# A change to a kernel

A Trainium2 kernel in Tile. Each change is traced through the code before it is run; then its result is given, and at the end why.

## The inputs

From the reference program:

~~~python
D_MODEL = 1024
BATCH = 1
SEQ = 2048
DEPTH = 1
HEAD_DIM = 64
N_ATTN_HEADS = 12
ATTN_WIDTH = N_ATTN_HEADS * HEAD_DIM
N_FOURIER_GROUPS = 4
FOURIER_GROUP_DIM = 64
FOURIER_WIDTH = N_FOURIER_GROUPS * FOURIER_GROUP_DIM
MIX_WIDTH = ATTN_WIDTH + FOURIER_WIDTH
IN_PROJ_WIDTH = 3 * ATTN_WIDTH + FOURIER_WIDTH
DILATED_PATTERNS = ((128, 1), (512, 4), (2048, 16))
N_REL_BUCKETS = 32
REL_MAX_DISTANCE = 1024
D_FF = 2816
CONV_WIDTH = 3
EPS = 1e-6
NEG_INF = -1e30
kernel_name = "hymba_dilated_fnet_convglu_block"
_first_inputs = setup_inputs
_narrow_inputs = setup_inputs
~~~

The reference program's inputs, by name, type and shape:

~~~text
x: float32 [1, 2048, 1024]
norm_mix_gain: float32 [1, 1024]
w_in: float32 [1, 1024, 2560]
attn_out_gain: float32 [1, 768]
rel_bias_table: float32 [32, 12]
fourier_w: float32 [1, 4, 64, 64]
fourier_b: float32 [1, 4, 64]
fourier_out_gain: float32 [1, 256]
w_out: float32 [1, 1024, 1024]
norm_ffn_gain: float32 [1, 1024]
w_gate: float32 [1, 1024, 2816]
w_val: float32 [1, 1024, 2816]
conv_w: float32 [1, 3, 2816]
conv_b: float32 [1, 2816]
w_down: float32 [1, 2816, 1024]
final_norm_gain: float32 [1024]
~~~

## The kernel

This version passes the check below. Parts that the changes do not touch are left out, as marked.

~~~python
import math
from contextlib import ExitStack
import numpy as np
import concourse.bass as bass
import concourse.tile as tile
import concourse.bass_isa as bass_isa
from concourse import mybir
F32 = mybir.dt.float32
F16 = mybir.dt.float16
BF16 = mybir.dt.bfloat16
I32 = mybir.dt.int32
AF = mybir.ActivationFunctionType
OP = mybir.AluOpType
AX = mybir.AxisListType.X
PSUM = bass.MemoryType.PSUM
DRAM = bass.MemoryType.DRAM
S = 2048
D = 1024
NH = 12
HD = 64
NP = NH // 2
KT = D // 128
# ... lines 23 to 25 left out
NF = DFF // 128
# ... lines 27 to 30 left out
RW = HD + 2
# ... lines 32 to 34 left out
def _shape_constants():
# ... lines 36 to 40 left out
    for b, (_, d) in enumerate(BRANCHES):
# ... lines 42 to 50 left out
                hot[bucket[u], b * 384 + u] = 1.0
            else:
                mask[0, b * 384 + u] = NEG
    r = np.arange(16)[:, None, None]
    i = np.arange(128)[None, :, None]
    s2 = np.arange(128)[None, None, :]
    ang = 2 * np.pi * (((r * s2) % 2048) / 2048 + ((s2 * i) % 128) / 128)
    tw = np.stack([np.cos(ang), np.sin(ang)]) * 2.0 ** 14
    hi = tw.astype(np.float16)
    lo = (tw - hi.astype(np.float64)).astype(np.float16)
    dft = np.stack([hi, lo], 0).transpose(3, 2, 1, 0, 4).copy()
    c = np.arange(64)
    a = 2 * np.pi * ((c[:, None] * c[None, :]) % 64) / 64
    ch = np.zeros((2, 128, 128), np.float32)
    for k, m in enumerate((np.cos(a), np.sin(a))):
        ch[k, :64, :64] = m
        ch[k, 64:, 64:] = m
    return {
        "c_hot": hot,
        "c_mask": mask,
        "c_dft": dft,
        "c_chan": ch.transpose(1, 0, 2).copy(),
        "c_eye": np.eye(128, dtype=np.float32),
    }
def sub(ap, off, dims):
    return bass.AP(tensor=ap.tensor, offset=ap.offset + off, ap=dims)
class Block:
    def __init__(self, tc, io, dbg=None, pairs=NP, stop=None):
        self.tc, self.nc, self.io = tc, tc.nc, io
        self.dbg = dbg or {}
# ... lines 81 to 90 stand in the diff
        s = sm.tile([128, n], F32, name=name + "_s")
        nc.vector.tensor_scalar(s.bitcast(I32), p.bitcast(I32), -1, (254 + up) << 23, op0=OP.mult, op1=OP.add)
        inv = sm.tile([128, n], F32, name=name + "_i")
        nc.vector.tensor_scalar(inv, p, 2.0 ** -up, None, op0=OP.mult)
        return s, inv
    def split(self, hi, lo, src, scale):
        nc = self.nc
        nc.scalar.activation(hi, src, AF.Copy, scale=scale)
        nc.vector.scalar_tensor_tensor(lo, src, scale, hi, op0=OP.mult, op1=OP.subtract)
    def split_w(self, hi, lo, src, scale):
        nc = self.nc
        nc.vector.tensor_scalar(src, src, scale, None, op0=OP.mult)
        nc.scalar.activation(hi, src, AF.Copy)
        nc.gpsimd.tensor_tensor(lo, src, hi, op=OP.subtract)
    def rstd(self, ss, dim, name, unit2=None):
        nc, sm = self.nc, self.small
        n = ss.shape[-1]
        v = sm.tile([128, n], F32, name=name + "_v")
        if unit2 is None:
            nc.vector.tensor_scalar(v, ss, 1.0 / dim, EPS, op0=OP.mult, op1=OP.add)
        else:
            nc.vector.tensor_scalar(v, ss, unit2, 1.0 / dim, op0=OP.mult, op1=OP.mult)
            nc.vector.tensor_scalar(v, v, EPS, None, op0=OP.add)
        y = sm.tile([128, n], F32, name=name + "_y")
        nc.scalar.activation(y, v, AF.Sqrt)
        r = sm.tile([128, n], F32, name=name + "_r")
        nc.vector.reciprocal(r, y)
        t = sm.tile([128, n], F32, name=name + "_t")
        nc.vector.tensor_tensor(t, r, v, op=OP.mult)
# ... lines 120 to 123 left out
    def rsqrt(self, r, v, name):
        nc, sm = self.nc, self.small
# ... lines 126 to 130 left out
        for _ in range(3):
# ... lines 132 to 148 left out
    def run(self):
        tc, nc, io = self.tc, self.nc, self.io
        with ExitStack() as ctx:
# ... lines 152 to 154 left out
            with self.pool("smK", 1) as self.small:
# ... lines 156 to 159 left out
            with ExitStack() as mid:
                ec = mid.enter_context
                self.wst = ec(self.pool("wst", 2))
                with self.pool("smA", 3) as self.small:
                    self.mixer()
                if self.stop in ("attn", "mixer"):
                    nc.sync.dma_start(self.out_ap, self.attn_d[:, :self.pairs * 128] if self.stop == "attn" else self.four_d)
                    self.wp.release()
                    return
                self.small = ec(self.pool("smB", 3))
                self.A0 = ec(self.pool("ga", 1)).tile([128, 7, 2, 4, 128], F16, name="A0")
                self.h2T = ec(self.pool("h2", 1)).tile([128, 2, KT, S], F16, name="h2T")
# ... lines 172 to 176 left out
            with self.pool("smD", 3) as self.small:
# ... lines 178 to 182 left out
    def consts(self):
# ... lines 184 to 194 left out
        with self.tc.tile_pool(name="psc", bufs=1, space=PSUM) as ps:
# ... lines 196 to 201 left out
        for j, (a, b) in enumerate(((R_MIX, R_ATT), (R_ATT, R_FOU), (R_FOU, R_FFN), (R_FFN, R_CW))):
            nc.vector.tensor_reduce(gm[:, j:j + 1], vec[:, a:b], axis=AX, op=OP.max, apply_absolute_value=True)
        s, self.gain_inv = self.pow2(gm, 9, "gain", 4)
        self.gs = c.tile([128, 24], F32, name="gs")
        self.ginv = c.tile([128, 4], F32, name="ginv")
        sm = c.tile([128, 4], F32, name="sm")
# ... lines 208 to 215 left out
    def load_w(self, src, col, width, row_w, kts, tag, up=13, split_pool=None, name=None):
        nc = self.nc
        st = self.wst.tile([128, kts, width], F32, name="wst_" + tag)
        nc.sync.dma_start(st, sub(src, col, [[row_w, 128], [128 * row_w, kts], [1, width]]))
        am = self.small.tile([128, 1], F32, name="am_" + tag)
        nc.vector.tensor_reduce(am, st.rearrange("p k n -> p (k n)"), axis=AX, op=OP.max, apply_absolute_value=True)
        s, inv = self.pow2(am, up, "w" + tag)
        w = split_pool.tile([128, 2, kts, width], F16, name=name or "w_" + tag)
        self.split_w(w[:, 0], w[:, 1], st, s[:, 0:1])
        return w, inv
    def to_T(self, rows_of, dst, kt0, kts, gcol, mk, n_t0, n_t):
        nc = self.nc
        for k in range(kts):
            t = mk()
            for j in range(n_t):
                nc.tensor.transpose(t[:, j * 128:(j + 1) * 128], rows_of[j][:, k * 128:(k + 1) * 128], self.eye)
            sl = slice(n_t0 * 128, (n_t0 + n_t) * 128)
            self.split(dst[:, 0, kt0 + k, sl], dst[:, 1, kt0 + k, sl], t[:, :n_t * 128],
                       self.gs[:, gcol + k:gcol + k + 1])
    def mixer(self):
        tc, nc, io = self.tc, self.nc, self.io
        self.v_d = self.dram.tile([S, NP, 2 * VW], F16, name="v_d")
        self.qk, self.al, self.G = {}, {}, None
        self.acc_d = [None] + [self.dram.tile([NP, S, 2 * RW], F32, name=f"acc_d{b}") for b in (1, 2)]
        with ExitStack() as ctx:
            ec = ctx.enter_context
            hT = tc.alloc_tile_pool(name="hT", bufs=1, side="right", reuse_waits="tile")
            self.hT = hT.tile([128, 2, KT, S], F16, name="hT")
            self.qkp = ec(self.pool("qkp", 1))
            with self.pool("pv", 1) as pv, self.pool("fu", 1) as fu, self.pool("psS", 1, PSUM) as self.ps:
                self.mm_bufs, self.fu = 8, fu
                wv = self.load_w(io["w_in"], 2 * AW, 256, IN_W, KT, "v", split_pool=pv)
                with self.pool("xr", 1, side="right") as xr:
                    self.x_chunk(xr, 0)
                    wf, finv = self.load_w(io["w_in"], 3 * AW, FW, IN_W, KT, "v", split_pool=xr, name="wf")
                    self.finv = self.const.tile([128, 1], F32, name="finv")
# ... lines 252 to 260 stand in the diff
                            self.x_chunk(xr, c)
                            self.values(pv, wv, 0, range(2 * c, 2 * c + 2))
                        self.fourier_in(wf, uT, c)
                        if c == 2:
                            self.channel_map(xr)
                        for _ in range(16):
                            next(qk)()
                with self.pool("bv", 1, side="right") as bv:
                    self.bias_vectors(bv)
                with self.pool("fg", 1, side="right") as fg:
                    v1 = self.v_units(pv, 1)
                    self.fourier(fg, uT, self.finv, v1)
                    for u in v1:
                        u()
                    self.out_weights(fg)
# ... lines 276 to 284 stand in the diff
            self.at = ec(self.pool("at", 1))
            self.ps = ec(self.pool("psA", 1, PSUM))
            self.mm_bufs = 2
            self.attention(hT)
    def mmtile(self):
        return self.ps.tile([128, 512], F32, name="mm", bufs=self.mm_bufs)
    def bias_vectors(self, bv):
        nc, io, c = self.nc, self.io, self.const
        if True:
            hot = bv.tile([32, 1152], F32, name="hot")
            nc.scalar.dma_start(hot, io["c_hot"])
            tab = bv.tile([32, NH], F32, name="tab")
            nc.scalar.dma_start(tab, io["rel_bias_table"])
            mk = bv.tile([NH, 1152], F32, name="mk")
            nc.scalar.dma_start(mk, sub(io["c_mask"], 0, [[0, NH], [1, 1152]]))
            out = bv.tile([NH, 1152], F32, name="bvo")
            for j in range(3):
                t = self.mmtile()
                sl = slice(j * 384, (j + 1) * 384)
                nc.tensor.matmul(t[:NH, :384], tab, hot[:, sl], start=True, stop=True)
                nc.vector.tensor_tensor(out[:, sl], t[:NH, :384], mk[:, sl], op=OP.add)
            one = self.dram.tile([NH, 1152], F32, name="bias_1")
            nc.scalar.dma_start(one, out)
            self.bias_1 = one
            self.bias_d = self.dram.tile([NP, 128, 6 * 384], F32, name="bias_d")
            self.spread_bias(0)
    def spread_bias(self, p):
        if p < self.pairs:
            self.dma(self.bias_d[p], sub(self.bias_1, p * 6 * 384, [[0, 128], [1, 6 * 384]]))
    def x_chunk(self, xr, c):
        nc, io = self.nc, self.io
        rows = []
        for j in range(4):
# ... lines 318 to 321 left out
            ss = self.small.tile([128, 1], F32, name="xss")
# ... lines 323 to 326 left out
        self.to_T(rows, self.hT, 0, KT, R_MIX, self.mmtile, 4 * c, 4)
    def v_units(self, pv, j):
        wv = self.load_w(self.io["w_in"], 2 * AW + 256 * j, 256, IN_W, KT, "v", split_pool=pv)
        for t2 in range(S // 256):
            yield lambda t2=t2: self.values(pv, wv, j, range(t2, t2 + 1))
    def values(self, pv, wv, j, t2s):
        nc, io, hT = self.nc, self.io, self.hT
        w, inv = wv
        if j not in self.v_inv:
            iv = self.const.tile([128, 1], F32, name=f"vinv{j}")
            nc.vector.tensor_scalar(iv, inv, self.ginv[:, 0:1], 2.0 ** 19, op0=OP.mult, op1=OP.mult)
            self.v_inv[j] = iv
        for t2 in t2s:
            o = self.mmtile()
            for a in range(2):
                tok = slice((2 * t2 + a) * 128, (2 * t2 + a + 1) * 128)
                for k in range(KT):
                    self.mm3(o[:, a * 256:(a + 1) * 256], hT[:, 0, k, tok], hT[:, 1, k, tok],
                             w[:, 0, k], w[:, 1, k], k == 0, k == KT - 1)
            v = pv.tile([128, 2, 4, VW], F16, name="vrow", bufs=2)
            nc.gpsimd.memset(v[:, :, :, HD:HD + 1], 1.0)
            nc.gpsimd.memset(v[:, :, :, VW - 1:VW], 0.0)
            for a in range(2):
                oa = o[:, a * 256:(a + 1) * 256].rearrange("p (h d) -> p h d", d=HD)
                self.split(v[:, a, :, 0:HD], v[:, a, :, HD + 1:VW - 1], oa, 2.0 ** -19)
            nc.sync.dma_start(sub(self.v_d, t2 * 256 * NP * 2 * VW + j * 4 * VW,
                                  [[NP * 2 * VW, 128], [128 * NP * 2 * VW, 2], [1, 4 * VW]]),
                              v.rearrange("p a h d -> p a (h d)"))
    def qk_load(self, p):
        st = self.wst.tile([128, 2, KT, 128], F32, name="wst_v")
# ... lines 357 to 367 stand in the diff
        t = al[:, 0:1]
        nc.vector.tensor_tensor(t, inv[:, 0:1], inv[:, 1:2], op=OP.mult)
        nc.vector.tensor_scalar(t, t, self.ginv[:, 0:1], 2.0 ** 38 / 8, op0=OP.mult, op1=OP.mult)
        nc.vector.tensor_scalar(t, t, self.ginv[:, 0:1], None, op0=OP.mult)
# ... lines 372 to 383 stand in the diff
        Kd = qp.tile([128, 2, S], F16, name="Kd", bufs=2)
        Kl = qp.tile([128, S], F16, name="Kl", bufs=2)
        self.qk[p] = (Tq, Kd, Kl)
        keep = {}
        def part(c, i, k):
            sl = slice(c * 512, (c + 1) * 512)
            if k == 0:
                keep["o"] = self.mmtile()
            o = keep["o"]
            self.mm3(o, w[:, i, 0, k], w[:, i, 1, k], hT[:, 0, k, sl], hT[:, 1, k, sl], k == 0, k == KT - 1)
            if k < KT - 1:
                return
            hi = qp.tile([128, 512], F16, name="qkh", bufs=2)
            lo = qp.tile([128, 512], F16, name="qkl", bufs=2) if i == 0 else Kl[:, sl]
            self.split(hi, lo, o, 2.0 ** -19)
            a, b = slice(0, 64), slice(64, 128)
            dst = Tq if i == 0 else Kd
            src = lo if i == 0 else hi
            def put():
                self.dma(dst[a, 0, sl], hi[a])
                self.dma(dst[b, 1, sl], hi[b])
                self.dma(dst[b, 0, sl], src[a])
                self.dma(dst[a, 1, sl], src[b])
            self.after(1, put)
        for c in range(S // 512):
            for i in range(2):
                for k in range(KT):
                    yield lambda c=c, i=i, k=k: part(c, i, k)
    def after(self, n, fn):
        if self.G is None:
            fn()
        else:
            self.timers.setdefault(self.G + n, []).append(fn)
    def load_bias(self, p, b):
        w, off = (256, 0) if b < 2 else (128, 64)
        t = self.at.tile([128, 2, w], F32, name=f"bias{b}", bufs=1 + b // 2)
        for h in range(2):
            base, pitch = p * 128 * 6 * 384 + (3 * h + b) * 384 + 127 + off, 6 * 384 - 1
            self.dma(t[:, h], sub(self.bias_d, base, [[pitch, 128], [1, w]]))
        self.bias[p, b] = t
    def scale_bias(self, p, b):
        self.nc.vector.tensor_scalar(self.bias[p, b], self.bias[p, b], self.al[p][:, 2:3], None, op0=OP.mult)
    def v_blocks(self, p, b):
        d = BRANCHES[b][1]
        v = self.vb[p, b] = self.at.tile([128, 16, 2, VW], F16, name="vb", bufs=2)
        n = S // d // 128
        row = NP * 2 * VW
        for r in range(d) if n > 1 else [0]:
            dims = [[d * row, 128], [128 * d * row, n] if n > 1 else [row, 16], [1, 2 * VW]]
            cnt = n if n > 1 else 16
            self.dma(v[:, r * n:r * n + cnt].rearrange("p n h d -> p n (h d)"),
                     sub(self.v_d, p * 2 * VW + r * row, dims))
    def order(self, p):
        return (2, 1, 0) if p + 1 == self.pairs else (0, 1, 2)
    def plan(self, p):
        at = lambda n, fn: self.timers.setdefault(40 * p + n, []).append(fn)
        n = p + 1
        last = n == self.pairs
        if not last:
            at(0, lambda: self.spread_bias(n))
            for b, load, scale in ((0, 18, 32), (2, 22, 33), (1, 34, 46)):
# ... lines 445 to 453 stand in the diff
            if nxt[0] < self.pairs:
                at(g + 4, lambda nxt=nxt: self.v_blocks(*nxt))
            g += 8 if b == 2 else 16
        if p:
            for q4, load, mix in ((0, 3, 8), (1, 4, 13), (2, 14, 18), (3, 19, 23)):
                at(load, lambda q4=q4: self.others(p - 1, q4))
                at(mix, lambda q4=q4: self.mix(p - 1, q4, self.nc.gpsimd, 4))
        if last:
            for q4, load, mix, put in ((0, 27, 31, 3), (1, 28, 35, 3), (2, 32, 39, 3), (3, 36, 43, 0)):
                at(load, lambda q4=q4: self.others(p, q4))
                at(mix, lambda q4=q4, put=put: self.mix(p, q4, self.nc.gpsimd if put else self.nc.vector, put))
# ... lines 465 to 470 stand in the diff
        self.timers, self.pipe, self.R0, self.Ro, self.bias, self.vb = {}, [], {}, {}, {}, {}
        self.v_blocks(0, self.order(0)[0])
        for b in range(3):
            self.load_bias(0, b)
            self.scale_bias(0, b)
        self.G = 0
        for p in range(self.pairs):
            self.plan(p)
            fill = self.qk_units(p + 1) if p + 1 < self.pairs else self.fourier
            count = 0
            for b in self.order(p):
                for R, groups, fin in self.batches(p, b):
# ... lines 483 to 490 stand in the diff
                        if p + 2 == self.pairs and count == 36:
                            assert next(fill, None) is None
                            hT.release()
                            self.wp = tc.alloc_tile_pool(name="wp", bufs=1, side="right", reuse_waits="tile")
                            self.fourier = self.fourier_out()
        us = list(self.fourier)
        for _ in range(4):
            for fn in self.timers.pop(self.G, []):
                fn()
            self.step(None, None, us)
            us = []
            self.G += 1
        assert not self.timers
        self.G = None
        self.in_order(i0)
    def batches(self, p, b):
        at = self.at
        if b == 0:
            for q4 in range(4):
                R = at.tile([128, 4, 2, RW], F32, name="R0", bufs=7)
                groups = []
                for g in range(2):
                    m = 4 * q4 + 2 * g - 1
                    tiles = [(1, 0, m if m >= 0 else "edge"), (1, 0, m + 1)]
                    groups += [(tiles, h, 2 * g, g == 1 and h == 1) for h in range(2)]
                self.R0[p, q4] = R
                yield R, groups, None
        elif b == 1:
            for rho in range(4):
                R = at.tile([128, 4, 2, RW], F32, name="R", bufs=3)
# ... lines 521 to 524 left out
                yield R, groups, lambda R=R, rho=rho: self.rows_dma(R, self.acc_d[1], p * S * 2 * RW, 2 * RW, 4, rho,
                                                                    0, slice(0, 3), 3, out=True)
        else:
            for g in range(4):
                R = at.tile([128, 4, 2, RW], F32, name="R", bufs=3)
                tiles = [(16, 4 * g + j, None) for j in range(4)]
                yield R, [(tiles, h, 0, h == 1) for h in range(2)], lambda R=R, g=g: self.dma(
                    sub(self.acc_d[2], p * S * 2 * RW + 4 * g * 2 * RW, [[16 * 2 * RW, 128], [1, 4 * 2 * RW]]),
                    R.rearrange("p t h r -> p (t h r)"))
    def step(self, stages, fin, units):
        self.pipe.append((stages, fin))
        old = self.pipe[-3][0] if len(self.pipe) > 2 else None
        if old:
            old[2]()
        if stages:
            stages[0]()
        if old:
            old[3]()
        for u in units[:1]:
            u()
        if stages:
            stages[1]()
        if len(self.pipe) > 3:
            st, fin = self.pipe.pop(0)
            if st:
                st[4]()
            if fin:
                fin()
        for u in units[1:]:
            u()
    def others(self, p, q4):
        out = self.Ro[p, q4] = []
        for b in (1, 2):
            o = self.at.tile([128, 4, 2, RW], F32, name=f"Ro{b}", bufs=2)
# ... lines 559 to 565 stand in the diff
            self.after(put, store)
        else:
            store()
    def rows0(self, q4):
        return (0, slice(1, 4), 0) if q4 == 0 else (4 * q4 - 1, slice(0, 4), None)
    def rows_dma(self, R, dst, base, row, d, r, m0, full, edge, out=False, w=None):
        w = w or row
        L = S // d
        parts = [(slice(0, 128), full, [[d * row, 128], [128 * d * row, full.stop - full.start], [1, w]],
                  (64 + 128 * m0) * d + r)]
        if edge is not None:
            e = slice(edge, edge + 1)
            parts += [(slice(0, 64), e, [[d * row, 64], [1, w]], r),
                      (slice(64, 128), e, [[d * row, 64], [1, w]], (L - 64) * d + r)]
        for pp, tt, dims, tok in parts:
            v = R[pp, tt]
            v = v.rearrange("p t h r -> p t (h r)") if len(dims) == 3 else v.rearrange("p t h r -> p (t h r)")
            m = sub(dst, base + tok * row, dims)
            if out:
                self.dma(m, v)
            else:
                self.dma(v, m)
    def group(self, p, h, b, tiles, R, t0):
        nc, at, ps = self.nc, self.at, self.ps
        d = BRANCHES[b][1]
        L = S // d
        nk = L // 128
        hs = slice(h * 64, h * 64 + 64)
        def seq(r, j0, n):
            return slice(r + j0 * d, r + (j0 + n - 1) * d + 1, d)
        plan, o = [], 0
        for (_, r, m) in tiles:
# ... lines 598 to 613 left out
        def scores():
            s_ps = ps.tile([128, 512], F32, name="s", bufs=2)
            for (o, wd, _, pieces) in plan:
                for (pp, qs, ks, _) in pieces:
                    nc.tensor.matmul(s_ps[pp, o:o + wd], Tq[:, h, qs], Kd[:, h, ks], start=True, stop=False)
                    nc.tensor.matmul(s_ps[pp, o:o + wd], Tq[hs, h, qs], Kl[hs, ks], start=False, stop=True)
            s_sb = at.tile([128, 512], F32, name="s_sb", bufs=4)
            for j, (o, wd, bc, _) in enumerate(plan):
                nm = R[:, t0 + j, h, RW - 1:RW]
                nc.vector.tensor_tensor_reduce(s_sb[:, o:o + wd], s_ps[:, o:o + wd], bias[:, h, bc:bc + wd],
                                               alpha[:, 1:2], 3.0e38, OP.add, OP.min, nm)
            keep["p"] = s_sb
        def expo():
            s_sb = keep["p"]
            for j, (o, wd, _, _) in enumerate(plan):
                nm = R[:, t0 + j, h, RW - 1:RW]
                nc.scalar.activation(s_sb[:, o:o + wd], s_sb[:, o:o + wd], AF.Exp, scale=-1.0, bias=nm)
        def turn():
            pt = ps.tile([128, 512], F32, name="pt", bufs=2)
            for o in range(0, tot, 128):
                nc.tensor.transpose(pt[:, o:o + 128], keep["p"][:, o:o + 128], self.eye)
            pT = at.tile([128, 2, 512], F16, name="pT", bufs=2)
            nc.scalar.activation(pT[:, 0, :tot], pt[:, :tot], AF.Copy, scale=2.0 ** 14)
            keep["pt"], keep["pT"] = pt, pT
        def rest():
            pt, pT = keep["pt"], keep["pT"]
            nc.vector.scalar_tensor_tensor(pT[:, 1, :tot], pt[:, :tot], 2.0 ** 14, pT[:, 0, :tot],
                                           op0=OP.mult, op1=OP.subtract)
        def sums():
            pT = keep["pT"]
            for j0 in range(0, len(plan), 2):
                av = ps.tile([128, 512], F32, name="av", bufs=2)
                for j in range(2):
                    o, wd, _, pieces = plan[j0 + j]
                    a = j * (HD + 1)
                    for (pp, _, _, blocks) in pieces:
                        for i, n in enumerate(blocks):
                            c = slice(o + i * 128 + pp.start, o + i * 128 + pp.stop)
                            d = av[pp, a:a + HD + 1]
                            self.mm3(d, pT[:, 0, c], pT[:, 1, c], vb[:, n, h, :HD + 1], vb[:, n, h, HD + 1:],
                                     i == 0, i == len(blocks) - 1)
# ... lines 655 to 664 stand in the diff
        e = sm.tile([128, 3, 8], F32, name="mg_e")
# ... lines 666 to 671 stand in the diff
        nc.vector.tensor_tensor(el[:, 0], el[:, 0], el[:, 1], op=OP.add)
        nc.vector.tensor_tensor(el[:, 0], el[:, 0], el[:, 2], op=OP.add)
        rc = sm.tile([128, 8], F32, name="mg_r")
        nc.vector.reciprocal(rc, el[:, 0])
        nc.vector.tensor_scalar(rc, rc, self.v_inv[p // 2], None, op0=OP.mult)
        nc.vector.tensor_tensor(e, e, rc[:, None, :].to_broadcast([128, 3, 8]), op=OP.mult)
        m = at.tile([128, 8, HD], F32, name="mo", bufs=2)
        for i in range(3):
            dst = m if i == 0 else V[i][:, :, :HD]
            eng.tensor_tensor(dst, V[i][:, :, :HD], e[:, i, :, None].to_broadcast([128, 8, HD]), op=OP.mult)
            if i:
                eng.tensor_tensor(m, m, dst, op=OP.add)
        return m
    def fourier_in(self, wf, uT, c):
        sl = slice(c * 512, (c + 1) * 512)
        for j in range(2):
            o = self.mmtile()
            for k in range(KT):
                js = slice(j * 128, (j + 1) * 128)
                self.mm3(o, wf[:, 0, k, js], wf[:, 1, k, js], self.hT[:, 0, k, sl], self.hT[:, 1, k, sl],
                         k == 0, k == KT - 1)
            self.split(uT[j][:, 0, sl], uT[j][:, 1, sl], o, 2.0 ** -19)
    def channel_map(self, xr):
        nc, io, sm = self.nc, self.io, self.small
        ch = xr.tile([128, 2, 128], F32, name="ch")
        nc.sync.dma_start(ch, io["c_chan"])
        wb = xr.tile([128, 2, 128], F32, name="wb")
        nc.gpsimd.memset(wb, 0.0)
        for g in range(4):
# ... lines 701 to 703 left out
        for j in range(2):
            o = self.mmtile()
# ... lines 706 to 708 left out
        am = sm.tile([128, 1], F32, name="am_f")
        nc.vector.tensor_reduce(am, cwf.rearrange("p a b n -> p (a b n)"), axis=AX, op=OP.max, apply_absolute_value=True)
        s, cinv = self.pow2(am, 13, "wf")
        cw = self.fu.tile([128, 2, 2, 2, 128], F16, name="cw")
# ... lines 713 to 715 left out
    def fourier(self, fp, uT, inv, fill):
        nc, io, sm = self.nc, self.io, self.small
# ... lines 718 to 720 left out
        nc.vector.tensor_tensor(kp, inv, cinv, op=OP.mult)
# ... lines 722 to 727 left out
        X = [G[:, r] for r in range(9)]
        Y = [None] + [G[:, 8 + r] for r in range(1, 8)]
        def residue(r, n):
            tw = fp.tile([128, 2, 2, 128], F16, name="tw", bufs=2)
            nc.scalar.dma_start(tw, io["c_dft"][:, r])
            o = self.mmtile()
# ... lines 734 to 737 left out
            z = fp.tile([128, 2, 768], F16, name="z", bufs=2)
            self.split(z[:, 0, 256:], z[:, 1, 256:], o, 2.0 ** -20)
            nc.vector.tensor_scalar(z[:, :, :256], z[:, :, 512:], -1.0, None, op0=OP.mult)
            g = self.mmtile()
# ... lines 742 to 744 left out
        A, B = OP.add, OP.subtract
        tt = nc.vector.tensor_tensor
        for r in range(8):
            u = next(fill, None)
            if u:
                u()
            if r == 0:
                nc.scalar.activation(X[0], residue(0, 256)[:, :256], AF.Copy)
                nc.scalar.activation(X[8], residue(8, 256)[:, :256], AF.Copy)
# ... lines 754 to 756 left out
            nc.scalar.activation(m, g, AF.Copy)
# ... lines 758 to 761 left out
    def dft16(self, fp, X, Y):
# ... lines 763 to 766 left out
        A, B, M = OP.add, OP.subtract, OP.mult
# ... lines 768 to 784 left out
        def put(s1, u, v, op):
# ... lines 786 to 788 left out
        def ends(s1, C, Sn):
            put(s1, C, Sn, B)
            put(16 - s1, C, Sn, A)
# ... lines 792 to 796 left out
        put(0, E[0], e, A)
        put(8, E[0], e, B)
# ... lines 799 to 835 left out
    def out_weights(self, fp):
        nc, io, sm = self.nc, self.io, self.small
        self.wo_d = self.dram.tile([128, 2, KT, D], F16, name="wo_d")
        self.wo_c = self.const.tile([128, 2], F32, name="wo_c")
        for n in range(2):
            st, am = [], sm.tile([128, 2], F32, name="am_o")
            for i in range(2):
                t = self.wst.tile([128, KT, 256], F32, name="wst_v")
                nc.sync.dma_start(t, sub(io["w_out"], n * 512 + i * 256, [[D, 128], [128 * D, KT], [1, 256]]))
                nc.vector.tensor_reduce(am[:, i:i + 1], t.rearrange("p k n -> p (k n)"), axis=AX, op=OP.max,
                                        apply_absolute_value=True)
                st.append(t)
            nc.vector.tensor_tensor(am[:, 0:1], am[:, 0:1], am[:, 1:2], op=OP.max)
            s, inv = self.pow2(am[:, 0:1], 13, "wo")
            nc.vector.tensor_scalar(self.wo_c[:, n:n + 1], inv, self.ginv[:, 1:2], None, op0=OP.mult)
            for i in range(2):
                w = fp.tile([128, 2, KT, 256], F16, name="wo_s")
                self.split_w(w[:, 0], w[:, 1], st[i], s[:, 0:1])
                for x in range(2):
                    nc.sync.dma_start(self.wo_d[:, x, :, n * 512 + i * 256:n * 512 + (i + 1) * 256], w[:, x])
    def fourier_out(self):
        nc, io, sm = self.nc, self.io, self.small
        w = self.qkp.tile([128, 2, 2, KT, 128], F16, name="wqk").rearrange("p x i k n -> p x i (k n)")
# ... lines 859 to 862 left out
        def load(g, i):
# ... lines 864 to 881 left out
        def turn(c, k):
            if not mT:
                mT.extend(self.qkp.tile([128, 2, S], F16, name=n, bufs=2) for n in ("Tq", "Kd"))
            t = self.mmtile()
# ... lines 886 to 890 left out
        def x_load(i):
            xs[i] = self.wst.tile([128, KT, 256], F32, name="wst_v").rearrange("p (j k) n -> p j (k n)", j=2)
            self.dma(xs[i], sub(io["x"], 2 * i * 128 * D, [[D, 128], [128 * D, 2], [1, D]]))
        def part(t, n):
# ... lines 895 to 898 left out
            o = self.mmtile()
# ... lines 900 to 903 left out
            if n:
                e = self.wp.tile([128, AW], F32, name="fo", bufs=2)[:, :512]
                nc.scalar.activation(e, o, AF.Copy, scale=self.wo_c[:, n:n + 1])
# ... lines 907 to 909 left out
            if n == 1 and t % 2 == 1:
                self.after(1, lambda: self.dma(sub(self.x2_d, (t - 1) * 128 * D, [[D, 128], [128 * D, 2], [1, D]]),
                                               xs[t // 2]))
        for i in range(4):
            load(0, i)
        yield lambda: norm(0)
        for c in range(4):
            if c == 2:
                yield lambda: norm(1)
                self.wo = self.wp.tile([128, 2, 6, D], F16, name="wo")
# ... lines 920 to 925 left out
            if c == 1:
                for i in range(4):
                    load(1, i)
# ... lines 929 to 934 left out
    def load_rows(self, c):
        self.rows[c] = [self.wp.tile([128, AW], F32, name="mrow", bufs=4) for _ in range(4)]
        for j in range(4):
            self.tok_dma(self.rows[c][j], 4 * c + j, self.attn_d, AW)
    def turn_rows(self, c, mk):
        nc, sm, rows = self.nc, self.small, self.rows[c]
        ss = sm.tile([128, 4], F32, name="mss")
        for j in range(4):
            sq = self.wp.tile([128, AW], F32, name="fo", bufs=2)
            nc.scalar.activation(sq, rows[j], AF.Square, accum_out=ss[:, j:j + 1])
        nc.vector.tensor_scalar(ss, ss, 1.0 / AW, EPS, op0=OP.mult, op1=OP.add)
        r = sm.tile([128, 4], F32, name="mrs")
        self.rsqrt(r, ss, "mrs")
        for j in range(4):
            nc.vector.tensor_scalar(rows[j], rows[j], r[:, j:j + 1], None, op0=OP.mult)
        self.mTs[c] = self.wp.tile([128, 2, 6, 512], F16, name="mT", bufs=2)
        self.to_T(rows, self.mTs[c], 0, 6, R_ATT, mk, 0, 4)
    def out_proj(self):
        tc, nc, io, sm = self.tc, self.nc, self.io, self.small
        with ExitStack() as ctx:
# ... lines 955 to 978 left out
            def turned(c):
                for k in range(KT):
# ... lines 981 to 990 left out
            for c in range(n):
                project(c, 0)
                if c + 1 < n:
                    self.turn_rows(c + 1, mk)
                if c + 2 < n:
                    self.load_rows(c + 2)
# ... lines 997 to 1005 left out
    def glu(self):
# ... lines 1007 to 1013 left out
        with ExitStack() as ctx:
            ec = ctx.enter_context
            T = ec(self.pool("T", 1, side="right")).tile([128, 3, 2, 4, H], F16, name="T")
# ... lines 1017 to 1020 left out
            self.A1 = gp.tile([128, 7, 2, 4, 128], F16, name="A1")
            W = [self.W0, self.glu_weights(1, False)]
# ... lines 1023 to 1030 left out
            A, inv = W[0]
# ... lines 1032 to 1043 left out
            for j in range(NF):
                if j:
                    gt, val = [go.tile([128, S], F32, name=n) for n in ("gt", "val")]
                else:
                    for n, d in (("X", gt[:, :H]), ("Y", gt[:, H:]), ("Z", val[:, :H]), ("W", val[:, H:])):
                        nc.scalar.activation(d, bank[n], AF.Copy)
                if j:
                    A, inv = W[j % 2]
                    bank = {n: ps.tile([128, H], F32, name=n) for n in "XYZW"}
                    p1 = ga.tile([128, H], F32, name="p1")
                    add, sub_ = OP.add, OP.subtract
# ... lines 1055 to 1057 left out
                    nc.scalar.activation(p1, bank["X"], AF.Copy)
# ... lines 1059 to 1065 left out
                    nc.scalar.activation(gt[:, :H], bank["X"], AF.Copy)
# ... lines 1067 to 1073 left out
                self.glu_act(ga, j, gt, val, inv)
                self.down_scale(gp, j)
    def h_sums(self, tt, B):
# ... lines 1077 to 1079 left out
        A_, S_ = OP.add, OP.subtract
# ... lines 1081 to 1088 left out
        def out(dst, t, eng):
            nc.scalar.activation(dst[0], t, AF.Copy)
            eng(dst[1], t, dst[0], op=S_)
# ... lines 1092 to 1102 left out
    def glu_weights(self, j, plain):
        nc, io, sm = self.nc, self.io, self.small
        f = self.wst.tile([128, KT, 256], F32, name="wst_v").rearrange("p (s k) n -> p s (k n)", s=4)
# ... lines 1106 to 1108 left out
        am = sm.tile([128, 2], F32, name="am_g")
        for i in range(2):
            nc.vector.tensor_reduce(am[:, i:i + 1], f[:, 2 * i:2 * i + 2].rearrange("p s n -> p (s n)"), axis=AX,
                                    op=OP.max, apply_absolute_value=True)
        s, inv = self.pow2(am, 12, "wg", 2)
        nc.vector.tensor_scalar(inv, inv, self.ginv[:, 3:4], None, op0=OP.mult)
        for i in range(2):
            nc.vector.tensor_scalar(f[:, 2 * i:2 * i + 2], f[:, 2 * i:2 * i + 2], s[:, i:i + 1], None, op0=OP.mult)
        A = (self.A1 if j % 2 else self.A0)
        if plain:
            self.parts(A[:, :4], f)
        else:
            g = self.wst.tile([128, KT, 256], F32, name="wst_v").rearrange("p (s k) n -> p s (k n)", s=4)
            tt = nc.vector.tensor_tensor
            tt(g[:, 0], f[:, 3], f[:, 2], op=OP.add)
            tt(g[:, 1], g[:, 0], f[:, 0], op=OP.subtract)
            tt(g[:, 2], f[:, 0], f[:, 3], op=OP.subtract)
            tt(g[:, 3], f[:, 1], g[:, 1], op=OP.subtract)
            self.parts(A[:, :3], f[:, :3])
            self.parts(A[:, 3:], g)
        return A, inv
    def parts(self, dst, src):
        hi, lo = [dst[:, :, x].rearrange("p s k n -> p s (k n)") for x in range(2)]
        self.nc.scalar.activation(hi, src, AF.Copy)
        self.nc.gpsimd.tensor_tensor(lo, src, hi, op=OP.subtract)
    def glu_act(self, go, j, gt, val, inv):
        nc, sm = self.nc, self.small
        cw = sm.tile([128, 3], F32, name="cw3")
        nc.vector.tensor_scalar(cw, self.vec[:, R_CW + j:R_CB:NF], inv[:, 0:1], None, op0=OP.mult)
# ... lines 1138 to 1143 left out
        for x in (1, 0):
            hs = slice(x * S // 2, (x + 1) * S // 2)
            stt(val[:, hs], val[:, hs], inv[:, 1:2], t[:, hs], op0=OP.mult, op1=OP.mult)
            nc.vector.tensor_reduce(self.a_max[:, x, j:j + 1], val[:, hs], axis=AX, op=OP.max, apply_absolute_value=True)
            nc.sync.dma_start(self.a_d[j][:, hs], val[:, hs])
    def down_scale(self, gp, j):
        nc = self.nc
        st = gp.tile([128, D], F32, name="dws")
        nc.sync.dma_start(st, sub(self.io["w_down"], j * 128 * D, [[D, 128], [1, D]]))
        am = self.small.tile([128, 1], F32, name="am_d")
        nc.vector.tensor_reduce(am, st, axis=AX, op=OP.max, apply_absolute_value=True)
        s, inv = self.pow2(am, 13, "wd")
        nc.vector.tensor_copy(self.winv[:, j:j + 1], inv)
        nc.vector.tensor_copy(self.wscl[:, j:j + 1], s)
    def down(self):
        tc, nc, io, sm = self.tc, self.nc, self.io, self.small
        with ExitStack() as ctx:
# ... lines 1161 to 1166 left out
            am = self.a_max[:, 0]
            nc.vector.tensor_tensor(am, am, self.a_max[:, 1], op=OP.max)
            _, ap = self.pow2(am, 0, "amx", NF)
            nc.vector.tensor_tensor(ap, ap, winv, op=OP.mult)
            top = sm.tile([128, 1], F32, name="a_top")
            nc.vector.tensor_reduce(top, ap, axis=AX, op=OP.max)
# ... lines 1173 to 1177 left out
            for c in range(S // 512):
                sl = slice(c * 512, (c + 1) * 512)
                o = [ps.tile([128, 512], F32, name=f"d{i}") for i in range(8)]
                for k in range(NF):
                    at = dp.tile([128, 512], F32, name="at", bufs=6)
                    nc.sync.dma_start(at, self.a_d[k][:, sl])
                    if c == 0:
                        st = dp.tile([128, D], F32, name="dst", bufs=3)
                        nc.scalar.dma_start(st, sub(io["w_down"], k * 128 * D, [[D, 128], [1, D]]))
                        w[k] = dp.tile([128, 2, D], F16, name=f"wd{k}")
                        self.split(w[k][:, 0], w[k][:, 1], st, self.wscl[:, k:k + 1])
                    aT = dp.tile([128, 2, 512], F16, name="aT", bufs=4)
                    self.split(aT[:, 0], aT[:, 1], at, sa[:, k:k + 1])
# ... lines 1191 to 1223 left out
~~~

## The check

Each version is built for the chip and then run in the instruction-level simulator with its race detector on. The run must end, and the outputs must be finite and agree with the reference within bounds. A version can fail by a data race, a semaphore race, a deadlock, NaN or inf, wrong values, a read of memory that it has not written, or a refusal by the build. The simulator fills memory that was never written with NaN and refuses most reads of bytes that still belong to an earlier tile. Tile gives a tile its slot at its first write; tiles of one tag take their slots in the order in which the code first writes them, while other ready work may be reordered; a deadlock over slots is found when the kernel is built.

## Change 1, to the kernel above

~~~diff
--- before.py
+++ after.py
@@ -81,10 +81,13 @@
         self.pairs = pairs
         self.stop = stop
         self.v_inv = {}
-    def pow2(self, amax, up, name, n=1):
+    def all_max(self, amax, name, n=1):
+        t = self.small.tile([128, n], F32, name=name + "_a")
+        self.nc.gpsimd.partition_all_reduce(t, amax, 128, bass_isa.ReduceOp.absmax)
+        return t
+    def pow2(self, amax, up, name, n=1, reduced=False):
         nc, sm = self.nc, self.small
-        t = sm.tile([128, n], F32, name=name + "_a")
-        nc.gpsimd.partition_all_reduce(t, amax, 128, bass_isa.ReduceOp.absmax)
+        t = amax if reduced else self.all_max(amax, name, n)
         nc.vector.tensor_scalar(t, t, 2.0 ** -90, 2.0 ** 90, op0=OP.max, op1=OP.min)
         p = sm.tile([128, n], F32, name=name + "_p")
         nc.vector.tensor_scalar(p.bitcast(I32), t.bitcast(I32), 0x7F800000, None, op0=OP.bitwise_and)
@@ -252,9 +255,7 @@
                     nc.vector.tensor_copy(self.finv, finv)
                     uT = [fu.tile([128, 2, S], F16, name=f"uT{j}") for j in range(2)]
                     self.values(pv, wv, 0, range(0, 2))
-                    self.qk_load(0)
-                    self.qk_scale(0)
-                    self.qk_split(0)
+                    self.qk_weights(0)
                     qk = self.qk_units(0)
                     for c in range(4):
                         if c:
@@ -276,9 +277,7 @@
                     for u in self.v_units(pv, 2):
                         u()
                     if self.pairs > 1:
-                        self.qk_load(1)
-                        self.qk_scale(1)
-                        self.qk_split(1)
+                        self.qk_weights(1)
             if self.stop == "mixer":
                 self.wp = hT
                 return
@@ -357,11 +356,16 @@
         for i in range(2):
             self.dma(st[:, i], sub(self.io["w_in"], i * AW + p * 128, [[IN_W, 128], [128 * IN_W, KT], [1, 128]]))
         self.qk_w = st
+    def qk_max(self, i):
+        if i == 0:
+            self.qk_m = self.small.tile([128, 2], F32, name="am_qk")
+        self.nc.vector.tensor_reduce(self.qk_m[:, i:i + 1], self.qk_w[:, i].rearrange("p k n -> p (k n)"), axis=AX, op=OP.max,
+                                     apply_absolute_value=True)
+        if i:
+            self.qk_m = self.all_max(self.qk_m, "wqk", 2)
     def qk_scale(self, p):
         nc, st = self.nc, self.qk_w
-        am = self.small.tile([128, 2], F32, name="am_qk")
-        nc.vector.tensor_reduce(am, st.rearrange("p i k n -> p i (k n)"), axis=AX, op=OP.max, apply_absolute_value=True)
-        s, inv = self.pow2(am, 13, "wqk", 2)
+        s, inv = self.pow2(self.qk_m, 13, "wqk", 2, reduced=True)
         for i in range(2):
             nc.vector.tensor_scalar(st[:, i], st[:, i], s[:, i:i + 1], None, op0=OP.mult)
         al = self.small.tile([128, 4], F32, name="alpha")
@@ -372,12 +376,19 @@
         nc.vector.tensor_scalar(al[:, 1:2], t, -1.0, None, op0=OP.mult)
         nc.vector.tensor_scalar(al[:, 2:3].bitcast(I32), t.bitcast(I32), -1, 254 << 23, op0=OP.mult, op1=OP.add)
         self.al[p] = al
-    def qk_split(self, p):
-        w = self.qkp.tile([128, 2, 2, KT, 128], F16, name="wqk")
+    def qk_split(self, i):
+        if i == 0:
+            self.wqk = self.qkp.tile([128, 2, 2, KT, 128], F16, name="wqk")
+        w = self.wqk[:, i]
+        self.nc.scalar.activation(w[:, 0], self.qk_w[:, i], AF.Copy)
+        self.nc.gpsimd.tensor_tensor(w[:, 1], self.qk_w[:, i], w[:, 0], op=OP.subtract)
+    def qk_weights(self, p):
+        self.qk_load(p)
         for i in range(2):
-            self.nc.scalar.activation(w[:, i, 0], self.qk_w[:, i], AF.Copy)
-            self.nc.gpsimd.tensor_tensor(w[:, i, 1], self.qk_w[:, i], w[:, i, 0], op=OP.subtract)
-        self.wqk = w
+            self.qk_max(i)
+        self.qk_scale(p)
+        for i in range(2):
+            self.qk_split(i)
     def qk_units(self, p):
         nc, qp, hT, w = self.nc, self.qkp, self.hT, self.wqk
         Tq = qp.tile([128, 2, S], F16, name="Tq", bufs=2)
@@ -445,9 +456,12 @@
                 at(load, lambda b=b: self.load_bias(n, b))
                 at(scale, lambda b=b: self.scale_bias(n, b))
         if n + 1 < self.pairs:
-            at(4, lambda: self.qk_load(n + 1))
-            at(14, lambda: self.qk_scale(n + 1))
-            at(35, lambda: self.qk_split(n + 1))
+            at(6, lambda: self.qk_load(n + 1))
+            at(20, lambda: self.qk_max(0))
+            at(22, lambda: self.qk_max(1))
+            at(29, lambda: self.qk_scale(n + 1))
+            for i in range(2):
+                at(40 + i, lambda i=i: self.qk_split(i))
         g = 0
         for i, b in enumerate(self.order(p)):
             nxt = (p, self.order(p)[i + 1]) if i < 2 else (n, self.order(n)[0])
@@ -465,6 +479,12 @@
             at(35, lambda: self.load_rows(0))
             at(39, lambda: self.turn_rows(0, self.mmtile))
             at(42, lambda: self.load_rows(1))
+    def share(self, p, n):
+        if p + 1 == self.pairs:
+            return 1 + (n % 8 == 7)
+        if p + 2 == self.pairs:
+            return 2 * (n > 1)
+        return 0 if n < 3 else 1 if n >= 32 else 2
     def attention(self, hT):
         nc, tc = self.nc, self.tc
         i0 = len(nc.cur_bb.bb.instructions)
@@ -483,8 +503,7 @@
                     for tiles, h, t0, done in groups:
                         for fn in self.timers.pop(self.G, []):
                             fn()
-                        n = 2 if p + 1 < self.pairs or count % 8 == 7 else 1
-                        us = [u for u in (next(fill, None) for _ in range(n)) if u] if count else []
+                        us = [u for u in (next(fill, None) for _ in range(self.share(p, count))) if u]
                         self.step(self.group(p, h, b, tiles, R, t0), fin if done else None, us)
                         self.G += 1
                         count += 1
@@ -559,7 +578,14 @@
             self.rows_dma(o, self.acc_d[b], p * S * 2 * RW, 2 * RW, 1, 0, *self.rows0(q4))
             out.append(o)
     def mix(self, p, q4, eng, put):
-        m = self.merge(p, q4, [self.R0.pop((p, q4))] + self.Ro.pop((p, q4)), eng)
+        Rs = [self.R0.pop((p, q4))] + self.Ro.pop((p, q4))
+        e = self.weigh(Rs)
+        if put:
+            self.after(1, lambda: self.mixed(p, q4, Rs, e, eng, put))
+        else:
+            self.mixed(p, q4, Rs, e, eng, put)
+    def mixed(self, p, q4, Rs, e, eng, put):
+        m = self.merge(p, Rs, e, eng)
         store = lambda: self.rows_dma(m.rearrange("p (t h) r -> p t h r", h=2), self.attn_d, p * 128, AW, 1, 0,
                                       *self.rows0(q4), out=True, w=128)
         if put:
@@ -655,10 +681,9 @@
                 nc.scalar.activation(R[:, t0 + j0:t0 + j0 + 2, h, :HD + 1],
                                      av[:, :2 * (HD + 1)].rearrange("p (j v) -> p j v", j=2), AF.Copy)
         return scores, expo, turn, rest, sums
-    def merge(self, p, q4, Rs, eng):
-        nc, at, sm = self.nc, self.at, self.small
-        V = [R.rearrange("p t h r -> p (t h) r") for R in Rs]
-        nm = [v[:, :, RW - 1] for v in V]
+    def weigh(self, Rs):
+        nc, sm = self.nc, self.small
+        nm = [R.rearrange("p t h r -> p (t h) r")[:, :, RW - 1] for R in Rs]
         mn = sm.tile([128, 8], F32, name="mn")
         nc.vector.tensor_tensor(mn, nm[0], nm[1], op=OP.min)
         nc.vector.tensor_tensor(mn, mn, nm[2], op=OP.min)
@@ -666,6 +691,10 @@
         for i in range(3):
             nc.vector.tensor_tensor(e[:, i], mn, nm[i], op=OP.subtract)
         nc.scalar.activation(e, e, AF.Exp)
+        return e
+    def merge(self, p, Rs, e, eng):
+        nc, at, sm = self.nc, self.at, self.small
+        V = [R.rearrange("p t h r -> p (t h) r") for R in Rs]
         el = sm.tile([128, 3, 8], F32, name="mg_l")
         for i in range(3):
             nc.vector.tensor_tensor(el[:, i], e[:, i], V[i][:, :, HD], op=OP.mult)
~~~

### Trace

1. Diff, in order.
- `pow2` loses its all-reduce to `all_max` (tag `name_a`, pool `small`) and gains `reduced`.
- The two set-up sites call `qk_weights`.
- `qk_max(i)` fills one column of `am_qk` per call; the second call all-reduces into `wqk_a`.
- `qk_scale` takes `self.qk_m`.
- `qk_split(i)` writes half of `wqk` (qkp, one slot).
- Timers move: load 6, max 20 and 22, scale 29, split 40 and 41.
- `share` replaces the fixed fill count, and the count-0 exclusion goes.
- `mix` calls `weigh` at once and defers `mixed` by one group when `put` is nonzero.
- `merge` is cut into `weigh` (`mn`, `mg_e`) and `merge` (`mg_l`, `mg_r`, `mo`).

2. Does `pow2(reduced=True)` read written bytes? `qk_max(0)` creates `am_qk` and writes column 0. `qk_max(1)` writes column 1, then `self.qk_m = self.all_max(...)` reduces both on GpSimd, all in SBUF. `qk_scale` clamps that tile in place. Only one `wqk_a` is made per pair and smA has 3 slots, so holding it from 22 to 29 is harmless. The operands are the former ones, halved or renamed, in the same memories. Closed.

3. Is `wqk` right when its generator starts? Groups per pair: branch 0 gives 4x4 = 16, branch 1 gives 16, branch 2 gives 4x2 = 8, total 40. `plan(p)` splits weights for pair p+2 at 40p+40 and 40p+41, which are counts 0 and 1 of pair p+1. `qk_units` is a generator, so `w = self.wqk` is evaluated at the first `next`. That is count 3 (`n < 3` gives 0), or count 2 in pair `pairs-2`. Both follow count 1. Closed.

4. Is the single `wqk` slot free at count 0? A generator has 4x2x8 = 64 units. For an ordinary pair, counts 3..31 give 29x2 = 58 and counts 32..37 give 6, so the last unit is at 37 and its `put` at 38. The next split is at 40. In pair `pairs-2`, counts 2..35 offer 34x2 = 68, so the 64th is at count 33 and its copies at 34, before the assertion at count 36 and `hT.release()`. Closed.

5. Are `wst_v` and `alpha` safe? A load at 6 is last read at 41; the next load is at 46. `alpha` holds pairs p, p+1 and p+2 from count 29, three tiles in three slots, and pair p-1 has finished scoring. The last pair starts `fourier_out` at count 0, after all scores of pair `pairs-2` were traced, so its `wqk`, `Tq` and `Kd` tiles meet no later reader. Closed.

6. R0 has 7 slots. In an ordinary pair, four old tiles plus those first written at 0, 4 and 8 make seven. The eighth is written at count 12, and `mixed(p-1,0)` comes at 9. For `mo` (2 slots), creation at 9, 14, 19, 24 meets stores at 13, 18, 23, 28. Closed.

7. Last pair, timers by hand. The table `(0, 27, 31, 3), (1, 28, 35, 3), (2, 32, 39, 3), (3, 36, 43, 0)` now gives:
- q4=0: weigh 31, mixed 32, store 35.
- q4=1: weigh 35, mixed 36, store 39.
- q4=2: weigh 39, mixed 40, store 43.
- q4=3: all at 43.

The four closing trips run counts 40..43, so the store at 43 is still popped and `assert not self.timers` holds. `mo` for q4=3 takes q4=1's slot, whose store was at 39.

8. `Ro` has 2 slots per tag. `others(p,2)` is planned at 32 and stands before the appended `mixed(p,0)` in the list for 32. Does a slot cycle follow? The new DMA waits for q4=0's slot, whose readers on Vector and GpSimd depend on `e`, `R0` and the loaded rows, none of which needs that DMA. Other ready work may go ahead, so the printed lines show no cycle. The body of `in_order` is left out and not guessed at. At 36, `others(p,3)` against `mixed(p,1)` has the same form.

9. Who reads the q4=0 store? `at(35, lambda: self.load_rows(0))` is unchanged. Before the change the store was at 31+3 = 34, one count ahead. Now `mixed` runs at 32 and calls `self.after(put, store)` with `self.G` = 40p+32, appending to the list of 40p+35. `plan(p)` filled that list at count 0 with mix(1) and `load_rows(0)`. The loop `for fn in self.timers.pop(self.G, [])` runs in list order, so `load_rows(0)` is traced before the store.

10. Which bytes are these? `load_rows(0)` reads full `AW` = 768 columns of `attn_d` for row tiles 0..3. The store writes columns `p*128` to `p*128+127` = 640..767 with p = 5, for tokens 64..447 plus the edges 0..63 and 1984..2047. The body of `tok_dma` is left out. With plain rows 0..511 or with blocks shifted by 64, the chunk contains tokens 0..447, whose last 128 columns only this store writes. Earlier pairs write other columns.

11. Can a dependency repair it? Dependencies follow traced accesses: the load comes first, so the later store becomes a write after read and waits for the load. It is an ordered early read, not a race. The bytes at columns 640..767 have had no writer, and the simulator holds NaN there. `turn_rows(0)` at 39 squares them with `accum_out`, so the row scale would be NaN too. `load_rows(1)` at 42 follows the q4=1 store at 39 and is sound under the shifted blocks.

12. Weighing: the weight split, fill counts, R0 and `mo` close. The `Ro` order at 32 is a lesser doubt without a cycle in the printed lines. The early `load_rows(0)` holds on every schedule, because trace order fixes it. The forecast is a read of `attn_d` bytes that nothing has written, with NaN in the outputs as its consequence if the read itself is let through.

Verdict before the run: it reads memory that it has not written, or goes out of bounds (chance of passing: 4 in 100).

### Result

The version produced NaN or inf.

~~~text
NonfiniteError: attn_d_112 has 8192 nan elements, 16.666666666666664%
~~~

## Trying a fix

Steps 9 to 11 found it: 8192 NaN is 64 tokens by 128 columns, one sixth of a 64 by 768 edge read of attn_d by `load_rows(0)`. Deferring `mixed` moved the store; `mixed` must count that group inside `put`, which restores every store's old place.

~~~diff
--- before.py
+++ after.py
@@ -590,5 +590,5 @@
                                       *self.rows0(q4), out=True, w=128)
         if put:
-            self.after(put, store)
+            self.after(put - 1, store)
         else:
             store()
~~~

In the last pair the stores return to counts 34, 38 and 42, so the first is traced before `load_rows(0)` at 35 and the load must wait for it. Earlier pairs use put 4 and the last uses 3 or 0, so the delay never falls to zero and no popped list is appended to. The build already accepted the `Ro` order at 32 and 36. What remains is a later fault that the early stop hid, such as one in the changed fill schedule. Chance of passing: 88 in 100.

The patched version passed the check.

The run confirms that storing `put - 1` groups after `mixed` passes the check; the patched version was not run on a chip. It cures the fault and keeps the deferral of `mixed`. It gives up one group between merge and store in every pair. Moving `load_rows(0)` to 36 is another place by list order. That the read is an "edge read" is a guess, as `tok_dma` is left out.

## Why change 1 failed

Tile orders conflicting accesses to DRAM as they are traced, and within one count the timer list runs in the order of appending. A load placed there by `plan` is therefore traced before a store that `self.after` appends later. The rule comes from the code's lists and Tile's tracing in program order. Before the change the store stood one count ahead of `load_rows(0)`. A chip would be harmed too: the load would fetch whatever DRAM held, and the later store cannot mend it.

The trace in hindsight. The forecast was right, and by the real cause. Step 9 decided it by placing the store behind `load_rows(0)` in the list of 35; steps 10 and 11 named the unwritten columns and NaN.

Step 10 left the row layout open because `tok_dma` is not printed. The 64-row read favours the blocks shifted by 64, on which step 11's remark about `load_rows(1)` also rests. Step 8 left `in_order` unguessed; the patched version keeps `others(p, 2)` at 32 ahead of `mixed(p, 0)`, and `others(p, 3)` at 36 ahead of `mixed(p, 1)`, and it builds and passes, so that doubt is settled. The closures of steps 2 to 6 concern lines that the patched version shares, apart from the `mo` stores of step 6, which now come one count earlier.

To carry over. When a stage of a timer-driven schedule is deferred by one count, recompute the count of every store behind it against the fixed count of each load of that DRAM. On a tie, check which callback was appended first.
